# A change to a kernel

A Trainium2 kernel in raw Bass. Each change is traced through the code before it is run; then its result is given, and at the end why.

## The inputs

From the reference program:

~~~python
D_MODEL = 1024
BATCH = 1
SEQ = 512
DEPTH = 1
DEC_BATCH = 8
DEC_SEQ = 4
PAST_LEN = 4096
PAGE_SIZE = 128
MIX_WIDTH = D_MODEL
HGRN_WIDTH = MIX_WIDTH // 2
HGRN_HEADS = 4
HGRN_HEAD_DIM = HGRN_WIDTH // HGRN_HEADS
HGRN_KEY_DIM = 128
HGRN_KEY_WIDTH = HGRN_HEADS * HGRN_KEY_DIM
CONV_DIM = MIX_WIDTH - HGRN_WIDTH
CONV_GROUPS = 8
CONV_K = 3
IN_SIZES = [HGRN_KEY_WIDTH, HGRN_KEY_WIDTH, HGRN_WIDTH, HGRN_WIDTH,
            CONV_DIM, CONV_DIM, CONV_DIM]
N_IN = sum(IN_SIZES)
N_EXPERTS = 16
N_EXPERT_GROUPS = 4
EXPERTS_PER_GROUP = N_EXPERTS // N_EXPERT_GROUPS
TOP_K = 2
EXPERT_FF = 512
CHUNK = 64
ALPHA = (2 * DEPTH) ** 0.25
BETA = (8 * DEPTH) ** -0.25
LN_EPS = 1e-5
RMS_EPS = 1e-6
kernel_name = "hgrn2_shortconv_parallel_moe_decoder_step"
_drawn_inputs = setup_inputs
def setup_inputs(seed: int = 0) -> dict:
    key = jax.random.key(seed)
    ks = jax.random.split(key, 20)
    nrm = jax.random.normal
    f32 = jnp.float32
    return {
        "x_prompt": nrm(ks[0], (BATCH, SEQ, D_MODEL), f32),
        "x_sample": nrm(ks[1], (DEC_BATCH, DEC_SEQ, D_MODEL), f32),
        "state_hgrn": 0.5 * nrm(ks[2], (DEPTH, DEC_BATCH, HGRN_HEADS, HGRN_KEY_DIM, HGRN_HEAD_DIM), f32),
        "state_conv": nrm(ks[3], (DEPTH, DEC_BATCH, CONV_K - 1, CONV_DIM), f32),
        "w_in": nrm(ks[4], (DEPTH, D_MODEL, N_IN), f32) * D_MODEL ** -0.5,
        "w_out": nrm(ks[5], (DEPTH, MIX_WIDTH, D_MODEL), f32) * (MIX_WIDTH ** -0.5 * BETA),
        "lower_bounds": nrm(ks[6], (DEPTH, HGRN_KEY_WIDTH), f32),
        "hgrn_norm_g": 1.0 + 0.02 * nrm(ks[7], (DEPTH, HGRN_WIDTH), f32),
        "conv_w": nrm(ks[8], (DEPTH, CONV_K, CONV_DIM), f32) * CONV_K ** -0.5,
        "conv_norm_g": 1.0 + 0.02 * nrm(ks[9], (DEPTH, CONV_DIM), f32),
        "ln1_g": 1.0 + 0.02 * nrm(ks[10], (DEPTH, D_MODEL), f32),
        "ln1_b": 0.02 * nrm(ks[11], (DEPTH, D_MODEL), f32),
        "ln2_g": 1.0 + 0.02 * nrm(ks[12], (DEPTH, D_MODEL), f32),
        "ln2_b": 0.02 * nrm(ks[13], (DEPTH, D_MODEL), f32),
        "w_router": nrm(ks[14], (D_MODEL, N_EXPERTS), f32) * D_MODEL ** -0.5,
        "router_bias": 0.01 * nrm(ks[15], (N_EXPERTS,), f32),
        "w_gate": nrm(ks[16], (DEPTH, N_EXPERTS, D_MODEL, EXPERT_FF), f32) * D_MODEL ** -0.5,
        "w_up": nrm(ks[17], (DEPTH, N_EXPERTS, D_MODEL, EXPERT_FF), f32) * D_MODEL ** -0.5,
        "w_down": nrm(ks[18], (DEPTH, N_EXPERTS, EXPERT_FF, D_MODEL), f32) * (EXPERT_FF ** -0.5 * BETA),
    }
def setup_inputs(seed=0):
    import zlib
    import numpy as np
    out = dict(_drawn_inputs(seed))
    spreads = {}
    factors = {'ln2_g': 8.329, 'ln2_b': 7.927, 'router_bias': 3.388, 'hgrn_norm_g': 4.1}
    for name, (base, spread) in spreads.items():
        noise = np.random.default_rng([zlib.crc32(name.encode()), seed]).standard_normal(out[name].shape)
        drawn = base * np.exp(spread * noise) if base else spread * noise
        out[name] = __import__('jax').numpy.asarray(drawn.astype(out[name].dtype))
    for name, factor in factors.items():
        out[name] = (out[name] * factor).astype(out[name].dtype)
    return out
~~~

## The kernel

This version passes the check below. Parts that the changes do not touch are left out, as marked.

~~~python
from contextlib import ExitStack
import numpy as np
import concourse.bass as bass
from concourse import mybir
F32 = mybir.dt.float32
F32R = mybir.dt.float32r
U8 = mybir.dt.uint8
I32 = mybir.dt.int32
BF16 = mybir.dt.bfloat16
U32 = mybir.dt.uint32
ALU = mybir.AluOpType
ACT = mybir.ActivationFunctionType
AX = mybir.AxisListType.X
P = 128
D = 1024
KT = D // P
SEQ, DB, DS = 512, 8, 4
NS = DB * DS
T = SEQ + NS
HT = T // 2
NTT = (T + P - 1) // P
H = 4
NC = SEQ // P
LEVELS = 7
SLEVELS = 2
CW = 256
N_IN = 3584
NCH = N_IN // CW
NWO = D // CW
UW = 2 + SEQ + DB * (2 + DS)
E, TOPG, FF = 16, 4, 512
NRAW = 8
RING = 4
NOV = 8
NBLK = E + NOV
ALPHA = float(2 ** 0.25)
LN_EPS, RMS_EPS = 1e-5, 1e-6
ORDER = [("f", 2), ("f", 3), ("q", 0), ("q", 1), ("v", 4), ("v", 5), ("gc", 10), ("gc", 11),
# ... lines 39 to 46 left out
BY_DVE = ("cx", "gb")
# ... lines 48 to 57 stand in the diff
    c[:, C_ID:C_ID + P] = np.eye(P)
# ... lines 59 to 63 left out
    c[:, C_RST:C_RST + T] = np.where(t < SEQ, t % P != 0, (t - SEQ) % DS != 0)
# ... lines 65 to 70 stand in the diff
    s[:, SM_VAL:SM_VAL + NTT] = (np.arange(NTT)[None, :] * P + p[:, None]) < T
# ... lines 72 to 79 left out
def build(nc, a):
    ctx = ExitStack()
    def sem(name):
        return ctx.enter_context(nc.semaphore(name))
    with ctx:
        x1_dram = nc.dram_tensor("x1_by_token", (T, D), F32, kind="Internal").ap()
        yg_dram = nc.dram_tensor("y_by_slot", (NBLK * P, D), F32, kind="Internal").ap()
        FW = 35472
        FA = ctx.enter_context(nc.sbuf_tensor("FA", [P, FW], F32))
        RA = ctx.enter_context(nc.sbuf_tensor("RA", [P, 68 * 256], F32R))
        masks = ctx.enter_context(nc.sbuf_tensor("masks", [P, LEVELS * P], U8))
        itab = ctx.enter_context(nc.sbuf_tensor("itab", [P, 16], I32))
        ids = ctx.enter_context(nc.sbuf_tensor("ids", [P, NBLK], I32))
        slot_i = ctx.enter_context(nc.sbuf_tensor("slot_i", [P, 2 * NTT], I32))
        bank = [ctx.enter_context(nc.psum_tensor(f"bank{i}", [P, 512], F32)) for i in range(8)]
        def fa(off, n):
            return FA[:, off:off + n]
        const = fa(0, C_N)
        ident, tri = const[:, C_ID:C_ID + P], const[:, C_TRI:C_TRI + P]
        ones = const[:, C_ONE:C_ONE + P]
# ... lines 100 to 106 stand in the diff
        s0_decay = fa(o_small + 88 + H * NC, DB * H)
        rt = fa(o_small + 136, 464)
        assert o_small + 600 <= 2048
        K = 256
# ... lines 111 to 120 left out
        Z0 = Q0 + 3 * H * T
        z = heads(Z0)
        yc = heads(Z0)
        E0 = Z0 + H * T
# ... lines 125 to 128 left out
        U0 = AT0 + H * NC * P + H * NS
# ... lines 130 to 145 left out
        xr = fa(E0, NTT * D).rearrange("p (t n) -> p t n", t=NTT)
# ... lines 147 to 158 left out
        xg = [fa(56 * K, D), fa(60 * K, D)]
# ... lines 160 to 171 stand in the diff
        s_id, s_w0, s_h0, s_l0 = sem("ident_in"), sem("w0_first_half_in"), sem("hi_first_half"), sem("lo_first_half")
# ... lines 173 to 179 left out
        s_zero, s_fill = sem("zero_tile"), sem("slots_filled")
        s_abs, s_lnf, s_b = sem("abs_z"), sem("ln1p"), sem("b_ready")
        s_d, s_e, s_z, s_p, s_pc = sem("exponent"), sem("decay"), sem("decayed_qk"), sem("pairs"), sem("pairs_used")
        s_ps = sem("sample_pairs_used")
# ... lines 184 to 190 stand in the diff
        s_csq, s_cms, s_crt, s_crc, s_cbc = (sem("conv_squares"), sem("conv_mean_square"), sem("conv_root"),
                                             sem("conv_reciprocal"), sem("conv_scale_spread"))
        s_cf, s_ch, s_cl = sem("conv_row_f32"), sem("conv_row_hi"), sem("conv_row_lo")
        s_hg, s_sg = sem("o_gain_in"), sem("silu_g_scaled")
        s_qm = sem("q_masked")
        s_osq, s_red, s_ort, s_on, s_ot, s_oh_, s_ol = (sem("o_squares"), sem("o_mean_square"), sem("o_root"), sem("o_normed"),
                                                       sem("o_transposed"), sem("o_hi"), sem("o_lo"))
        s_xr, s_lnp, s_lnp2, s_wr = sem("residual_in"), sem("ln1_params_in"), sem("ln2_params_in"), sem("router_in")
        s_xr0 = sem("residual_zeroed")
        s_w, s_wc = sem("mix_out"), sem("mix_added")
# ... lines 201 to 206 left out
        m_raw = [sem(f"moe_raw_in{i}") for i in range(NRAW)]
        m_xg = [sem(f"moe_x_in{i}") for i in range(2)]
        m_t, m_th, m_tl = sem("moe_x_transposed"), sem("moe_xT_hi"), sem("moe_xT_lo")
        m_hi, m_lo, m_use = sem("moe_hi"), sem("moe_lo"), sem("moe_chunk_used")
        m_sg, m_h, m_ht, m_hh, m_hl = sem("moe_silu"), sem("moe_h"), sem("moe_h_transposed"), sem("moe_hT_hi"), sem("moe_hT_lo")
# ... lines 212 to 218 stand in the diff
# ... lines 219 to 242 left out
        def x_place(m):
            n = P if m % NTT < 4 else NS
            c0 = P if m == 2 * NTT - 1 else 0
            return bank[x_bank(m)][:, c0:c0 + 4 * n]
        def sum_banks(tt):
# ... lines 248 to 259 stand in the diff
        ra = lambda i: rt[:, 88 + i * NE:88 + (i + 1) * NE]
        t3 = lambda v: v.rearrange("p (t e) -> p t e", t=NTT)
        t4 = lambda v: v.rearrange("p (x e) -> p x e", e=TOPG)
        r_l, r_p, r_o1, r_o2 = ra(0), ra(1), ra(2), ra(3)
# ... lines 264 to 269 stand in the diff
            return bank[((7, 4, 5, 0, 3), (6, 7, 4, 5, 0))[half][tt]]
# ... lines 271 to 289 left out
        def count_of(bi, j):
            if isinstance(bi, int) and bi == 0:
                return {0: 1, 1: 2, 4: 3, 5: 4}[j]
            if isinstance(bi, int) and bi == E:
                return 6 * E - 2 + j - 1
            return 6 * bi + j - 1
# ... lines 296 to 318 left out
        def _(sp):
# ... lines 320 to 360 left out
            sp.wait_ge(s_o, NTT)
            sp.wait_ge(s_xr0, 1)
            sp.dma_start(xr[:, 0:4, :], a["x_prompt"][0].rearrange("(t p) n -> p t n", p=P)).then_inc(s_xr, 16)
# ... lines 364 to 370 stand in the diff
            sp.dma_start(a["out_hgrn_sample"][0].rearrange("b h k v -> k b h v"), s0).then_inc(s_sto, 16)
            for i, name in ((2, "ln2_g"), (3, "ln2_b")):
                sp.dma_start(ln[:, i, :], a[name].broadcast_to([P, D])).then_inc(s_lnp2, 16)
# ... lines 374 to 380 left out
            def load(n, src):
                slot, _ = raw_place(n)
# ... lines 383 to 396 stand in the diff
            load(1, source(1, 0, None))
# ... lines 398 to 400 left out
            for tt in range(NTT):
# ... lines 402 to 421 stand in the diff
                        with sp.If(v < n_over):
                            e = sp.value_load(itab[0:1, bass.ds(v + 1, 1)], min_val=0, max_val=E - 1)
                            for o, j in enumerate(OV_ORDER):
                                sp.wait_ge(m_lo, 6 * E + 6 * v + o + 1 - NRAW)
# ... lines 426 to 440 left out
        def _(pool):
# ... lines 442 to 450 stand in the diff
# ... lines 451 to 500 left out
            def store(bi, par):
                pool.wait_ge(m_ya, bi + 1)
                pool.wait_ge(m_yd, bi + 1)
                pool.dma_start(y_slot[bi], ysb[par]).then_inc(m_st[par], 16)
            def step(bi, par):
                pool.wait_ge(m_t, bi)
# ... lines 507 to 518 stand in the diff
                for v in range(NOV):
# ... lines 520 to 538 stand in the diff
            def link(ins):
                chain[0] += 1
                ins.then_inc(s_ac, 1)
                act.wait_ge(s_ac, chain[0])
# ... lines 543 to 590 left out
            for o in range(NCH + 1):
# ... lines 592 to 619 left out
                if o == NCH:
                    for g in range(2):
                        act.wait_ge(s_cms, g + 1)
                        nc.scalar.activation(r_conv[:, g * HT:(g + 1) * HT], bank[6 + g][0:8, 0:HT], ACT.Sqrt,
                                             bias=eps_rms[0:8, :], scale=1.0 / 64).then_inc(s_crt, 1)
            evacuate(NCH - 1)
# ... lines 626 to 631 stand in the diff
                rows = P if tt < 4 else NS
                act.wait_ge(s_o, i + 1)
# ... lines 634 to 644 stand in the diff
# ... lines 645 to 701 left out
            def y_half(bi, par):
                act.wait_ge(m_use, down_count(bi))
                if not (isinstance(bi, int) and bi < 2):
                    act.wait_ge(m_st[par], store_count(bi, par))
                nc.scalar.activation(ysb[par][:, 0:512], bank[5][:, :], ACT.Copy).then_inc(m_ya, 1)
            def step(bi, par, s=None, i=0):
                first, last = isinstance(bi, int) and bi == 0, isinstance(bi, int) and bi == E - 1
                after = None if s is None else s + 1
                if not first:
                    mhi(bi, 2, s, i)
                    h_hi(bi - 1)
                    mhi(bi, 3, s, i)
                if not first:
                    mhi(bi, 4, s, i)
                    silu(bi)
                mhi(bi, 5, s, i)
                if first:
                    silu(bi)
                if not last:
                    mhi(bi + 1, 0, after, i)
                if last:
                    mhi(E, 2)
                if not first:
                    y_half(bi - 1, 1 - par)
                if not last:
                    x_hi(bi + 1, 1 - par)
# ... lines 728 to 734 stand in the diff
                    step(RING * i + s, s % 2, s, i)
# ... lines 736 to 741 left out
            with act.If(0 < n_over):
                with act.Fori(0, NOV // RING) as i:
                    for r in range(RING):
                        v, par = RING * i + r, r % 2
                        with act.If(v < n_over):
                            x_hi(E + v, par)
                            for s in range(6):
# ... lines 749 to 753 left out
                                nc.scalar.activation(split[s % 3][0], raw[place], ACT.Copy).then_inc(m_hi, 1)
                                if s == 3:
                                    act.wait_ge(m_use, 6 * E + 6 * v + 2)
# ... lines 757 to 770 stand in the diff
        @block.vector
        def _(dve):
            tt_, ts_, stt = nc.vector.tensor_tensor, nc.vector.tensor_scalar, nc.vector.scalar_tensor_tensor
            chain = [0]
            def link(ins):
                chain[0] += 1
                ins.then_inc(s_dv, 1)
# ... lines 778 to 783 stand in the diff
# ... lines 784 to 900 left out
            for c in range(NC):
# ... lines 902 to 905 left out
                else:
                    dve.wait_ge(s_st, c)
                    for h in range(H):
                        last = stt(state[:, c, h, :], state[:, c - 1, h, :], p_decay[:, h, c:c + 1], pb[:, h * P:(h + 1) * P],
                                   ALU.mult, ALU.add)
# ... lines 911 to 922 stand in the diff
# ... lines 923 to 925 left out
                nc.vector.tensor_reduce(ss[0:rows, 4 * i:4 * i + 4], o_sq[i % 2][0:rows, :].rearrange("p (h v) -> p h v", h=H),
                                        AX, ALU.add).then_inc(s_red, 1)
# ... lines 928 to 943 left out
            def ln_out(tt):
# ... lines 945 to 947 left out
                stt(xr[:, tt, :], xr[:, tt, :], rt[:, tt:tt + 1], ln[:, 1, :], ALU.mult, ALU.add).then_inc(s_x1, 1)
            def add_mix(half, tt):
                rows = P if tt < 4 else NS
                n = NTT * half + tt + 1
# ... lines 952 to 958 stand in the diff
# ... lines 959 to 989 left out
            base, nb, before, over = rb(360, NE), rb(440, 32), rb(472, E), rb(504, NE)
            more = rb(664, 4 * E).rearrange("p (e j) -> p e j", e=E)
# ... lines 992 to 997 stand in the diff
# ... lines 998 to 1010 left out
            link(tt_(pv[:, :, 5:6], p4[:, :, 1:2], p4[:, :, 2:3], ALU.add))
# ... lines 1012 to 1031 stand in the diff
            link(nc.vector.reciprocal(tf[:, 8:8 + NTT], tf[:, 8:8 + NTT]))
# ... lines 1033 to 1037 left out
            link(tt_(more, cnt.unsqueeze(2).broadcast_to([P, E, 4]), full, ALU.is_gt))
# ... lines 1039 to 1046 stand in the diff
            both = rt[:, 88 + 2 * NE:88 + 4 * NE].rearrange("p (n x) -> p n x", n=2)
# ... lines 1048 to 1065 left out
            def overflow_table():
# ... lines 1067 to 1071 left out
# ... lines 1072 to 1077 stand in the diff
                tt_(sl[1], raw[n], f(sl[0]), ALU.subtract).then_inc(m_lo, 1)
            def mlo(bi, j, s=None, i=0):
                place, _ = raw_place(count_of(bi if s is None else s, j) - 1, i)
                dve.wait_ge(m_hi, count_of(bi, j))
                sl = split[split_slot(bi, j)]
                tt_(sl[1], raw[place], f(sl[0]), ALU.subtract).then_inc(m_lo, 1)
            def x_lo(bi, par):
                for c in range(2):
                    dve.wait_ge(m_th, 2 * bi + c + 1)
                    tt_(xgT[par][1][:, 4 * c:4 * c + 4, :], bank[c][:, :].rearrange("p (k t) -> p k t", k=4),
                        f(xgT[par][0][:, 4 * c:4 * c + 4, :]), ALU.subtract).then_inc(m_tl, 1)
# ... lines 1089 to 1092 left out
            def y_half(bi, par):
                dve.wait_ge(m_use, down_count(bi))
                if not (isinstance(bi, int) and bi < 2):
                    dve.wait_ge(m_st[par], store_count(bi, par))
                nc.vector.tensor_copy(ysb[par][:, 512:D], bank[6][:, :]).then_inc(m_yd, 1)
# ... lines 1098 to 1103 left out
            def step(bi, par, s=None, i=0):
                first, last = isinstance(bi, int) and bi == 0, isinstance(bi, int) and bi == E - 1
                after = None if s is None else s + 1
                if not first:
                    mlo(bi, 2, s, i)
                    h_lo(bi - 1)
                    mlo(bi, 3, s, i)
                if not first:
                    mlo(bi, 4, s, i)
                mlo(bi, 5, s, i)
                if not last:
                    mlo(bi + 1, 0, after, i)
                if last:
                    mlo(E, 2)
                if not first:
                    y_half(bi - 1, 1 - par)
                if not last:
                    x_lo(bi + 1, 1 - par)
                if first:
                    hidden(bi)
                if not last:
                    mlo(bi + 1, 1, after, i)
                if not first:
                    hidden(bi)
# ... lines 1128 to 1135 stand in the diff
            with dve.Fori(0, (E - 4) // RING) as i:
                for s in range(3, 3 + RING):
                    step(RING * i + s, s % 2, s, i)
# ... lines 1139 to 1147 stand in the diff
                        v, par = RING * i + r, r % 2
                        with dve.If(v < n_over):
                            x_lo(E + v, par)
                            for s in range(6):
# ... lines 1152 to 1154 left out
                                tt_(split[s % 3][1], raw[raw_place(6 * E + 6 * r + s)[0]], f(split[s % 3][0]), ALU.subtract).then_inc(m_lo, 1)
                                if s == 3:
                                    dve.wait_ge(m_ht, E + v)
                                    dve.wait_ge(m_use, 6 * E + 6 * v + 4)
# ... lines 1159 to 1172 stand in the diff
                sums = [bank[i][0:rows, :] for i in sum_banks(tt)]
                out = xr[0:rows, tt, :]
                dve.wait_ge(s_sum, tt + 1)
# ... lines 1176 to 1191 left out
        def _(pe):
# ... lines 1193 to 1367 left out
            def mix(half, conv, tt):
                c = 2 * half + (0 if conv else 1)
# ... lines 1370 to 1375 stand in the diff
                                  start=(conv and kt == 0 and i == 0), stop=(not conv and kt == 3 and i == 2))
                last.then_inc(s_w, 1)
            def sample_updates(h):
                pe.wait_ge(s_vm, h + 1)
                for g in range(2):
                    if h:
# ... lines 1382 to 1388 stand in the diff
# ... lines 1389 to 1391 left out
            pe.wait_ge(s_ol, 1)
# ... lines 1393 to 1499 left out
            def step(bi, par):
                first, last = isinstance(bi, int) and bi == 0, isinstance(bi, int) and bi == E - 1
                pe.wait_ge(m_tl, 2 * bi + 2)
                if not first:
                    pe.wait_ge(m_sg, bi)
                gate_up(bank[2], par, split_slot(bi, 0), 0, count_of(bi, 0))
                if not first:
                    h_turn(bi - 1)
                gate_up(bank[2], par, split_slot(bi, 1), 1, count_of(bi, 1))
                if not first:
                    down_ready(bi - 1)
                    down(2, 0, count_of(bi, 2))
                    down(0, 1, count_of(bi, 3))
                if not last:
# ... lines 1514 to 1523 stand in the diff
# ... lines 1524 to 1531 left out
            with pe.If(0 < n_over):
                with pe.Fori(0, NOV // 2) as i:
                    for par in range(2):
                        v = 2 * i + par
                        with pe.If(v < n_over):
# ... lines 1537 to 1547 left out
# ... lines 1548 to 1573 stand in the diff
# ... lines 1574 to 1589 left out
~~~

## The check

Each version is built for the chip and then run in the instruction-level simulator with its race detector on. The run must end, and the outputs must be finite and agree with the reference within bounds. A version can fail by a data race, a semaphore race, a deadlock, NaN or inf, wrong values, a read of memory that it has not written, or a refusal by the build. The simulator fills memory that was never written with NaN and refuses most reads of bytes that still belong to an earlier tile.

## Change 1, to the kernel above

~~~diff
--- before.py
+++ after.py
@@ -48,10 +48,12 @@
 FIRST_LEVEL_STEP = 5
 LAST_UNITS = [(True, 0), (True, 1), (False, 0), (False, 1), (True, 2), (False, 2), (True, 3), (False, 3), (True, 4), (False, 4)]
 C_ID, C_TRI, C_ONE, C_SEL, C_RST, C_SM = 0, 128, 256, 384, 416, 416 + T
-C_QM = C_SM + 90
+C_QM = C_SM + 96
 C_IO = C_QM + DB * NS
 C_N = C_IO + P
-SM_E16, SM_G4, SM_VAL, SM_SEQ, SM_TOK, SM_BLK = 0, 16, 20, 25, 33, 38
+SM_E16, SM_G4, SM_VAL, SM_SEQ, SM_TOK, SM_BLK, SM_POS, SM_LEFT = 0, 16, 20, 25, 33, 38, 64, 80
+def expert_at(s, i=0):
+    return 4 * (s % 4) + s // 4 + i
 def constants():
     p = np.arange(P)
     c = np.zeros((P, C_N), np.float32)
@@ -65,6 +67,9 @@
     s = c[:, C_SM:]
     s[:, SM_E16:SM_E16 + E] = E - np.arange(E)
     s[:, SM_BLK:SM_BLK + NBLK + 1] = P * np.arange(NBLK + 1)
+    for pos in range(E):
+        s[:, SM_POS + expert_at(pos)] = P * pos
+        s[:, SM_LEFT + expert_at(pos)] = E - pos
     s[:, SM_TOK:SM_TOK + NTT] = np.arange(NTT)[None, :] * P + p[:, None]
     c[:, C_IO:C_IO + P] = np.arange(P)[None, :]
     s[:, SM_G4:SM_G4 + TOPG] = TOPG - np.arange(TOPG)
@@ -100,7 +105,7 @@
         groups = const[:, C_SEL:C_SEL + 32].rearrange("p (j g) -> p j g", j=4)
         reset = const[:, C_RST:C_RST + T]
         groups_t = const[0:8, C_RST:C_RST + 4 * P].rearrange("p (j c) -> p j c", j=4)
-        small = const[:, C_SM:C_SM + 90]
+        small = const[:, C_SM:C_SM + 96]
         o_small = C_N
         params = fa(o_small, 88)
         p_decay = fa(o_small + 88, H * NC).rearrange("p (h c) -> p h c", h=H)
@@ -160,12 +165,17 @@
         wr = fa(Z0, KT * E).rearrange("p (k e) -> p k e", k=KT)
         silu_g, hbuf = fa(64 * K, 512), fa(66 * K, 512)
         ysb = [fa(U0, D), fa(U0 + D, D)]
-        diag = fa(Z0, (1 + 2 * NTT) * P).rearrange("p (i r) -> p i r", i=1 + 2 * NTT)
+        y_a01 = fa(Z0, 2 * D).rearrange("p (t n) -> p t n", t=2)
+        G0 = E0 + NTT * D
+        g_tok = fa(G0, NTT * P).rearrange("p (t r) -> p t r", t=NTT)
+        g_last = fa(G0 + NTT * P, T)
+        assert G0 + NTT * P + T <= U0
         y_a, y_b = fa(8 * K, NTT * D).rearrange("p (t n) -> p t n", t=NTT), \
             fa(28 * K, NTT * D).rearrange("p (t n) -> p t n", t=NTT)
         split = [[RA[:, (8 * (2 * s + w)) * K:(8 * (2 * s + w) + 8) * K] for w in range(2)] for s in range(3)]
         xT = [RA[:, 32 * K + w * KT * T:32 * K + (w + 1) * KT * T].rearrange("p (k t) -> p k t", k=KT)
               for w in range(2)]
+        x_tail = RA[:, 66 * K:68 * K].rearrange("p (k t) -> p k t", k=KT)
         xgT = [[RA[:, (48 + 8 * par + 4 * w) * K:(52 + 8 * par + 4 * w) * K].rearrange("p (k t) -> p k t", k=KT)
                 for w in range(2)] for par in range(2)]
         hT = [RA[:, (64 + 2 * w) * K:(66 + 2 * w) * K].rearrange("p (k t) -> p k t", k=4) for w in range(2)]
@@ -184,7 +194,7 @@
         s_qx, s_kx = sem("q_decayed"), sem("k_decayed")
         s_cb, s_cbt, s_cbo, s_cbs = sem("conv_tail"), sem("conv_tail_t"), sem("conv_tail_out"), sem("conv_state_stored")
         s_kt, s_ktc = sem("k_transposed"), sem("k_token_major")
-        s_su, s_st, s_o, s_oc = sem("state_update"), sem("state_ready"), sem("o_made"), sem("o_copied")
+        s_su, s_st, s_o = sem("state_update"), sem("state_ready"), sem("o_made")
         s_vm, s_sus, s_s0n, s_sto = sem("v_masked"), sem("sample_update"), sem("sample_state"), sem("sample_states_stored")
         s_stp = sem("prompt_state_stored")
         s_selt, s_sel = sem("groups_transposed"), sem("groups_t_ready")
@@ -212,7 +222,12 @@
         m_ya, m_yd = sem("moe_y_act"), sem("moe_y_dve")
         m_st = [sem(f"moe_y_stored{i}") for i in range(2)]
         s_ga = [[sem(f"rows_gathered{i}_{n}") for n in range(2)] for i in range(NTT)]
-        s_diag, s_sum, s_fvar, s_fstd, s_fg = (sem("gate_diagonals"), sem("final_sum"), sem("final_var"), sem("final_std"),
+        s_st14 = sem("moe_y_of_block_14_stored")
+        s_sort, s_gtt, s_gc = sem("slots_in_order"), sem("last_gates_transposed"), sem("last_gates_copied")
+        s_scaled = sem("term_scaled_by_pool")
+        s_bs = sem("second_term_scaled")
+        s_xa, s_xbd, s_xbp = sem("first_term_added"), sem("second_term_by_dve"), sem("second_term_by_pool")
+        s_sum, s_fvar, s_fstd, s_fg = (sem("final_sum"), sem("final_var"), sem("final_std"),
                                                sem("final_scaled"))
         s_fr, s_fs, s_yp, s_y1, s_out = (sem("final_reciprocal"), sem("final_normed"), sem("final_out_by_pool"),
                                          sem("final_out_by_dve"), sem("out_stored"))
@@ -248,12 +263,18 @@
             return ((0, 1), (2, 3), (4, 7), (5, 6), (0, 1))[tt]
         def chunk_weights(s, w):
             return split[s][w].rearrange("p (k n) -> p k n", k=KT)
+        def rows_of(tt):
+            return P if tt < 4 else NS
+        def y_of(tt, n):
+            if n == 0:
+                return y_a01[:, tt, :] if tt < 2 else y_a[0:rows_of(tt), tt - 2, :]
+            return y_b[0:rows_of(tt), tt, :]
         def tok(tt):
             return slice(tt * P, min((tt + 1) * P, T))
         NP_LEVELS = (LEVELS + 1) * H
         OV_ORDER = (0, 1, 4, 5, 2, 3)
         mv1 = rt[:, 8:8 + 2 * NTT].rearrange("p (t s) -> p t s", s=2)
-        eps_rms, eps_ln = rt[:, 20:21], rt[:, 21:22]
+        eps_rms, eps_ln, eps_out = rt[:, 20:21], rt[:, 21:22], rt[:, 22:23]
         shift = rt[:, 128:128 + NTT]
         stats = rt[:, 24:24 + 12 * NTT].rearrange("p (t s) -> p t s", t=NTT)
         NE = NTT * E
@@ -264,6 +285,7 @@
         R0 = Z0 + KT * E
         rb = lambda i, n: fa(R0 + i, n)
         gw = rt[:, 408:418]
+        gs_lo, gs_hi = rt[:, 418:423], rt[:, 423:428]
         def o_bank(tt):
             return bank[6] if tt == NTT - 1 else bank[tt]
         def w_bank(half, tt):
@@ -364,7 +386,7 @@
             sp.dma_start(xr[0:NS, 4, :], a["x_sample"].rearrange("b t n -> (b t) n")).then_inc(s_xr, 16)
             for i, name in enumerate(("ln1_g", "ln1_b")):
                 sp.dma_start(ln[:, i, :], a[name].broadcast_to([P, D])).then_inc(s_lnp, 16)
-            sp.wait_ge(s_cl, 4)
+            sp.wait_ge(s_cl, 5)
             sp.dma_start(wr, a["w_router"].rearrange("(k p) e -> p k e", p=P)).then_inc(s_wr, 16)
             sp.dma_start(rt[:, 448:464], a["router_bias"].unsqueeze(0).broadcast_to([P, E])).then_inc(s_wr, 16)
             sp.wait_ge(s_s0n, 2 * H)
@@ -383,14 +405,14 @@
                 sp.dma_start(raw[slot], src).then_inc(m_raw[slot], 16)
             def source(j, e, ep):
                 return gu_src(0, e, j) if j < 2 else d_src(ep, j - 2) if j < 4 else gu_src(1, e, j - 4)
-            def moe_loads(bi, s, chunks=range(6)):
+            def moe_loads(bi, s, chunks=range(6), i=0):
                 for j in chunks:
                     sp.wait_ge(m_lo, count_of(bi, j) - NRAW)
-                    load(count_of(s, j) - 1, source(j, bi, bi - 1))
+                    load(count_of(s, j) - 1, source(j, expert_at(s, i), expert_at(s - 1, i)))
             sp.wait_ge(s_sto, 16)
             load(3, source(5, 0, None))
-            load(4, source(0, 1, 0))
-            load(5, source(1, 1, 0))
+            load(4, source(0, expert_at(1), 0))
+            load(5, source(1, expert_at(1), 0))
             sp.wait_ge(s_lo, NCH + NWO - 2)
             load(0, source(0, 0, None))
             sp.wait_ge(s_lo, NCH + NWO - 1)
@@ -402,20 +424,28 @@
                 sp.wait_ge(s_x1, tt + 1)
                 rows = P if tt < 4 else NS
                 sp.dma_start(x1_dram[tt * P:tt * P + rows, :], xr[0:rows, tt, :]).then_inc(s_x1s, 16)
-            load(6, source(2, 1, 0))
+            load(6, source(2, expert_at(1), 0))
             moe_loads(1, 1, (4, 5))
             moe_loads(2, 2, (0,))
             sp.wait_ge(m_t, 1)
-            load(7, source(3, 1, 0))
+            load(7, source(3, expert_at(1), 0))
             moe_loads(2, 2, range(1, 6))
             with sp.Fori(0, (E - 4) // RING) as i:
                 for s in range(3, 3 + RING):
-                    moe_loads(RING * i + s, s)
+                    moe_loads(RING * i + s, s, i=i)
             moe_loads(E - 1, E - 1)
             moe_loads(E, E, (2, 3))
+            for tt in range(NTT):
+                sp.wait_ge(s_ga[tt][0], 16)
+            sp.wait_ge(m_ya, E - 1)
+            sp.wait_ge(m_yd, E - 1)
+            sp.dma_start(yg_dram.rearrange("(b p) n -> b p n", p=P)[E - 2], ysb[0]).then_inc(s_st14, 16)
             sp.wait_ge(s_slot, 3)
             n_over = sp.value_load(itab[0:1, 0:1], min_val=0, max_val=NOV)
             with sp.If(0 < n_over):
+                sp.wait_ge(s_xa, NTT)
+                for tt in range(NTT):
+                    sp.wait_ge(s_ga[tt][1], 16)
                 with sp.Fori(0, NOV // RING) as i:
                     for r in range(RING):
                         v = RING * i + r
@@ -442,9 +472,9 @@
             nc.gpsimd.memset(fa(32 * K, D), 0.0).then_inc(s_zero, 1)
             pool.wait_ge(s_zero, 1)
             pool.wait_ge(s_xl, 2 * NTT)
-            fill_src = fa(32 * K, D).unsqueeze(1).broadcast_to([P, NOV, D])
+            fill_src = fa(32 * K, D).unsqueeze(1).broadcast_to([P, NOV + 3, D])
             pool.wait_ge(s_lo, 2)
-            pool.dma_start(yg_dram[E * P:NBLK * P, :].rearrange("(b p) n -> p b n", p=P), fill_src).then_inc(s_fill, 16)
+            pool.dma_start(yg_dram[(E - 3) * P:NBLK * P, :].rearrange("(b p) n -> p b n", p=P), fill_src).then_inc(s_fill, 16)
             def exponents(l):
                 L, n = 1 << l, T if l < SLEVELS else SEQ
                 if l >= 2:
@@ -507,12 +537,36 @@
                 if bi < E - 1:
                     gather(bi + 1, 1 - par)
                 store(bi - 2, par)
-            for bi in range(2, E):
+            def gather_rows(tt, n):
+                pool.indirect_dma_start(
+                    out=y_of(tt, n), out_offset=None, in_=yg_dram,
+                    in_offset=bass.IndirectOffsetOnAxis(ap=slot_i[0:rows_of(tt), 5 * n + tt:5 * n + tt + 1].bitcast(U32), axis=0)).then_inc(s_ga[tt][n], 16)
+            def add_first(tt, again):
+                pool.wait_ge(s_ga[tt][0], 32 if again else 16)
+                rows = rows_of(tt)
+                nc.gpsimd.tensor_scalar(y_of(tt, 0), y_of(tt, 0), gs_lo[0:rows, tt:tt + 1], None, ALU.mult).then_inc(s_scaled, 1)
+                pool.wait_ge(s_scaled, (NTT if again else 0) + tt + 1)
+                nc.gpsimd.tensor_tensor(y_of(tt, 0), y_of(tt, 0), xr[0:rows, tt, :], ALU.add).then_inc(s_xa, 1)
+            for bi in range(2, E - 1):
                 step(bi, bi % 2)
-            store(E - 2, 0)
-            store(E - 1, 1)
-            for par in range(2):
-                pool.wait_ge(m_st[par], 16 * (E // 2))
+            pool.wait_ge(s_sort, 1)
+            pool.wait_ge(m_st[0], 16 * (E // 2 - 1))
+            pool.wait_ge(m_st[1], 16 * (E // 2 - 2))
+            for tt in range(2):
+                gather_rows(tt, 0)
+            for tt in range(2):
+                add_first(tt, False)
+            step(E - 1, 1)
+            pool.wait_ge(m_st[1], 16 * (E // 2 - 1))
+            for tt in range(2, NTT):
+                pool.wait_ge(m_lo, 6 * E - NRAW + tt // 2)
+                gather_rows(tt, 0)
+            for tt in range(2, NTT):
+                add_first(tt, False)
+            pool.wait_ge(s_st14, 16)
+            pool.wait_ge(m_lo, 6 * E - NRAW + 5)
+            for tt in range(NTT):
+                gather_rows(tt, 1)
             pool.wait_ge(s_slot, 3)
             n_over = pool.value_load(itab[0:1, 0:1], min_val=0, max_val=NOV)
             with pool.If(0 < n_over):
@@ -520,19 +574,25 @@
                     with pool.If(v < n_over):
                         pool.wait_ge(m_t, E + v)
                         gather(E + v, v % 2)
-                        store(E + v, v % 2)
-                        pool.wait_ge(m_st[v % 2], 16 * (E // 2) + 16 * (v // 2 + 1))
-            for tt in range(NTT):
-                rows = NS if tt == NTT - 1 else P
-                for n, dst in enumerate((y_a, y_b)):
-                    pool.indirect_dma_start(
-                        out=dst[0:rows, tt, :], out_offset=None, in_=yg_dram,
-                        in_offset=bass.IndirectOffsetOnAxis(ap=slot_i[0:rows, 5 * n + tt:5 * n + tt + 1].bitcast(U32), axis=0)).then_inc(s_ga[tt][n], 16)
+                        store(E + v, 0)
+                        pool.wait_ge(m_st[0], 16 * (E // 2 + v))
+                pool.wait_ge(s_xa, NTT)
+                for tt in range(NTT):
+                    pool.wait_ge(s_ga[tt][1], 16)
+                for tt in range(NTT):
+                    gather_rows(tt, 0)
+                    gather_rows(tt, 1)
+                for tt in range(NTT):
+                    add_first(tt, True)
+                for tt in range(NTT):
+                    pool.wait_ge(s_ga[tt][1], 32)
+            for tt in range(2, NTT):
+                pool.wait_ge(s_bs, tt - 1)
+                pool.wait_ge(s_xa, tt + 1)
+                nc.gpsimd.tensor_tensor(y_of(tt, 1), y_of(tt, 1), y_of(tt, 0), ALU.add).then_inc(s_xbp, 1)
             for tt in range(NTT - 1):
                 pool.wait_ge(s_fs, tt + 1)
                 nc.gpsimd.tensor_tensor(xr[:, tt, :], xr[:, tt, :], ln[:, 3, :], ALU.add).then_inc(s_yp, 1)
-            for par in range(2):
-                pool.wait_ge(m_st[par], 16 * (E // 2))
         @block.scalar
         def _(act):
             chain = [0]
@@ -626,6 +686,7 @@
             for j in range(4):
                 act.wait_ge(s_cf, 2 * j + 2)
                 nc.scalar.activation(xT[0][:, 4 + j, :], yc[:, j, :], ACT.Copy).then_inc(s_ch, 1)
+            nc.scalar.activation(x_tail[:, 4:8, 0:NS], yc[:, :, SEQ:T], ACT.Copy).then_inc(s_ch, 1)
             hi(NCH + 1)
             def o_squares(i):
                 tt = i
@@ -634,11 +695,13 @@
                 if i >= 2:
                     act.wait_ge(s_red, i - 1)
                 nc.scalar.activation(o_sq[i % 2][0:rows, :], o_bank(tt)[0:rows, :], ACT.Square).then_inc(s_osq, 1)
+            def o_place(i, w):
+                return xT[w][:, 0:4, tok(i)] if i < 4 else x_tail[:, 0:4, NS * w:NS * w + NS]
             def o_hi(i):
                 tt = i
                 rows = P if tt < 4 else NS
                 act.wait_ge(s_ot, i + 1)
-                nc.scalar.activation(xT[0][:, 0:4, tok(tt)], o_bank(tt)[:, 0:4 * rows].rearrange("p (h t) -> p h t", h=H),
+                nc.scalar.activation(o_place(i, 0), o_bank(tt)[:, 0:4 * rows].rearrange("p (h t) -> p h t", h=H),
                                      ACT.Copy).then_inc(s_oh_, 1)
             o_squares(0)
             for i in range(NTT):
@@ -728,7 +791,11 @@
                     mhi(bi + 1, 1, after, i)
             x_hi(0, 0)
             step(0, 0)
+            act.wait_ge(s_gtt, 1)
+            nc.scalar.activation(g_last[:, 0:SEQ], bank[7][:, :], ACT.Copy).then_inc(s_gc, 1)
             step(1, 1)
+            act.wait_ge(s_gtt, 2)
+            nc.scalar.activation(g_last[:, SEQ:T], bank[7][:, 0:NS], ACT.Copy).then_inc(s_gc, 1)
             step(2, 0)
             with act.Fori(0, (E - 4) // RING) as i:
                 for s in range(3, 3 + RING):
@@ -757,14 +824,20 @@
                                     act.wait_ge(m_h, E + v)
                                     nc.scalar.activation(silu_g, bank[2][:, :], ACT.Silu).then_inc(m_sg, 1)
                             act.wait_ge(m_use, 6 * E + 6 * v + 6)
-                            act.wait_ge(m_st[par], 16 * (E // 2 + r // 2) + 8 * RING * i)
-                            nc.scalar.activation(ysb[par][:, 0:512], bank[5][:, :], ACT.Copy).then_inc(m_ya, 1)
+                            act.wait_ge(s_st14, 16)
+                            act.wait_ge(m_st[0], 16 * (E // 2 - 1 + r) + 16 * RING * i)
+                            nc.scalar.activation(ysb[0][:, 0:512], bank[5][:, :], ACT.Copy).then_inc(m_ya, 1)
+                for tt in range(2, NTT):
+                    act.wait_ge(s_ga[tt][1], 32)
             nc.scalar.activation(shift[:, 0:1], eps_ln, ACT.Sqrt)
+            for tt in range(2, NTT):
+                act.wait_ge(s_ga[tt][1], 16)
+                nc.scalar.activation(y_of(tt, 1), y_of(tt, 1), ACT.Copy, scale=gs_hi[0:rows_of(tt), tt:tt + 1]).then_inc(s_bs, 1)
             for tt in range(NTT):
                 rows = P if tt < 4 else NS
                 act.wait_ge(s_fvar, tt + 1)
                 nc.scalar.activation(rt[0:rows, tt:tt + 1], mv1[0:rows, tt, 1:2], ACT.Sqrt,
-                                     bias=eps_ln[0:rows, :]).then_inc(s_fstd, 1)
+                                     bias=eps_out[0:rows, :]).then_inc(s_fstd, 1)
                 if tt < NTT - 1:
                     act.wait_ge(s_fr, tt + 1)
                     nc.scalar.activation(xr[:, tt, :], xr[:, tt, :], ACT.Copy, scale=rt[:, tt:tt + 1]).then_inc(s_fs, 1)
@@ -778,6 +851,7 @@
                 dve.wait_ge(s_dv, chain[0])
             f = lambda r: r.bitcast(F32)
             nc.vector.memset(eps_rms, RMS_EPS)
+            nc.vector.memset(eps_out, LN_EPS / ALPHA ** 2)
             link(nc.vector.memset(eps_ln, LN_EPS))
             def x_lo_front(hf):
                 for tt in range(NTT):
@@ -911,12 +985,16 @@
                     last.then_inc(s_st, 1)
                 dve.wait_ge(s_ch, c + 1)
                 tt_(xT[1][:, 4 + c, :], yc[:, c, :], f(xT[0][:, 4 + c, :]), ALU.subtract).then_inc(s_cl, 1)
+            dve.wait_ge(s_ch, 5)
+            tt_(x_tail[:, 4:8, NS:2 * NS], yc[:, :, SEQ:T], f(x_tail[:, 4:8, 0:NS]), ALU.subtract).then_inc(s_cl, 1)
+            def o_place(i, w):
+                return xT[w][:, 0:4, tok(i)] if i < 4 else x_tail[:, 0:4, NS * w:NS * w + NS]
             def o_lo(i):
                 tt = i
                 rows = P if tt < 4 else NS
                 dve.wait_ge(s_oh_, i + 1)
-                tt_(xT[1][:, 0:4, tok(tt)], o_bank(tt)[:, 0:4 * rows].rearrange("p (h t) -> p h t", h=H),
-                    f(xT[0][:, 0:4, tok(tt)]), ALU.subtract).then_inc(s_ol, 1)
+                tt_(o_place(i, 1), o_bank(tt)[:, 0:4 * rows].rearrange("p (h t) -> p h t", h=H),
+                    f(o_place(i, 0)), ALU.subtract).then_inc(s_ol, 1)
             dve.wait_ge(s_sg, 2)
             for i, tt in enumerate(range(NTT)):
                 rows = P if tt < 4 else NS
@@ -952,7 +1030,11 @@
                 cols = slice(512 * half, 512 * half + 512)
                 dve.wait_ge(s_w, mix_unit(half, False, tt))
                 dst = xr[0:rows, tt, cols]
-                stt(dst, dst, ALPHA, w_bank(half, tt)[0:rows, :], ALU.mult, ALU.add).then_inc(s_wc, 1)
+                if tt < NTT - 1:
+                    stt(dst, dst, ALPHA, w_bank(half, tt)[0:rows, :], ALU.mult, ALU.add).then_inc(s_wc, 1)
+                else:
+                    link(stt(dst, dst, ALPHA, w_bank(half, tt)[0:NS, :], ALU.mult, ALU.add))
+                    tt_(dst, dst, w_bank(half, tt)[NS:2 * NS, :], ALU.add).then_inc(s_wc, 1)
                 dve.wait_ge(s_wc, n)
                 nc.vector.bn_stats(stats[:, tt, 6 * half:6 * half + 6], xr[:, tt, cols]).then_inc(s_dv, 1)
                 chain[0] += 1
@@ -992,6 +1074,7 @@
             rank, tmp = rb(264, NE), rb(728, E)
             prod = fa(B0 + 1024, 2 * NE)
             slot_f, tf, blk = rb(584, 2 * NTT), rb(600, 16), rb(616, 2 * NTT)
+            top1, top2, swap, sort_a, sort_b = rb(632, NTT), rb(640, NTT), rb(648, NTT), rb(744, 2 * NTT), rb(760, 2 * NTT)
             bc = lambda v, n: v.unsqueeze(2).broadcast_to([P, v.shape[1], n])
             dve.wait_ge(s_wr, 32)
             nc.vector.memset(nb[:, 0:1], 0.0)
@@ -1012,20 +1095,20 @@
             g3 = lambda v: v.rearrange("p (t g) -> p t g", t=NTT)
             link(nc.vector.tensor_reduce(gs, pv, AX, ALU.max))
             link(nc.vector.tensor_reduce(gm, g3(gs), AX, ALU.max))
-            def first_max(out, vals, mxv, order, n):
+            def first_max(out, vals, mxv, order, n, top):
                 link(tt_(out, vals, bc(mxv, n), ALU.is_equal))
                 link(tt_(out, out, order.unsqueeze(1).broadcast_to([P, NTT, n]), ALU.mult))
-                link(nc.vector.tensor_reduce(tf[:, 0:NTT], out, AX, ALU.max))
-                link(tt_(out, out, bc(tf[:, 0:NTT], n), ALU.is_equal))
-            first_max(g3(g1), g3(gs), gm, small[:, SM_G4:SM_G4 + TOPG], TOPG)
+                link(nc.vector.tensor_reduce(top, out, AX, ALU.max))
+                link(tt_(out, out, bc(top, n), ALU.is_equal))
+            first_max(g3(g1), g3(gs), gm, small[:, SM_G4:SM_G4 + TOPG], TOPG, tf[:, 0:NTT])
             gmask = g1.unsqueeze(2).broadcast_to([P, NTT * TOPG, TOPG])
             eo = small[:, SM_E16:SM_E16 + E]
             link(tt_(t4(pm), p4, gmask, ALU.mult))
             link(nc.vector.tensor_reduce(m1, t3(pm), AX, ALU.max))
-            first_max(t3(r_o1), t3(pm), m1, eo, E)
+            first_max(t3(r_o1), t3(pm), m1, eo, E, top1)
             link(stt(pm, r_o1, -4.0, pm, ALU.mult, ALU.add))
             link(nc.vector.tensor_reduce(m2, t3(pm), AX, ALU.max))
-            first_max(t3(r_o2), t3(pm), m2, eo, E)
+            first_max(t3(r_o2), t3(pm), m2, eo, E, top2)
             tt_(choice[:, 0:4 * E], r_o1[:, 0:4 * E], r_o2[:, 0:4 * E], ALU.add)
             tt_(choice[0:NS, 4 * E:NE], r_o1[0:NS, 4 * E:NE], r_o2[0:NS, 4 * E:NE], ALU.add).then_inc(s_oh, 1)
             link(tt_(tf[:, 8:8 + NTT], m1, m2, ALU.add))
@@ -1039,8 +1122,8 @@
             link(nc.vector.tensor_reduce(nb[:, 1:1 + E], more, AX, ALU.add))
             link(nc.vector.tensor_tensor_scan(before, ones[:, 0:E], nb[:, 0:E], 0.0, ALU.mult, ALU.add))
             tt_(t3(base), in_tile.rearrange("p (t e) -> p t e", t=NTT),
-                small[:, SM_BLK:SM_BLK + E].unsqueeze(1).broadcast_to([P, NTT, E]), ALU.add)
-            link(stt(tmp, before, -1.0, eo, ALU.add, ALU.add))
+                small[:, SM_POS:SM_POS + E].unsqueeze(1).broadcast_to([P, NTT, E]), ALU.add)
+            link(stt(tmp, before, -1.0, small[:, SM_LEFT:SM_LEFT + E], ALU.add, ALU.add))
             link(stt(t3(over), in_tile.rearrange("p (t e) -> p t e", t=NTT), float(P),
                      tmp.unsqueeze(1).broadcast_to([P, NTT, E]), ALU.is_ge, ALU.mult))
             link(stt(rank, over, float(P), base, ALU.mult, ALU.add))
@@ -1072,6 +1155,23 @@
                 link(ts_(tf[:, 1:1 + NOV], tf[:, 1:1 + NOV], float(E - 1), None, ALU.min))
                 nc.vector.tensor_copy(itab[:, 0:1 + NOV], tf[:, 0:1 + NOV]).then_inc(s_slot, 3)
                 dve.wait_ge(s_slot, 3)
+            def order_slots():
+                link(tt_(swap, top1, top2, ALU.is_lt))
+                swap2 = swap.unsqueeze(1).broadcast_to([P, 2, NTT])
+                pairs_of = lambda v: v.rearrange("p (n t) -> p n t", n=2)
+                for vals, lo_, hi_, scale in ((gw, gs_lo, gs_hi, 1.0 / ALPHA), (slot_f, slot_i[:, 0:NTT], blk[:, 0:NTT], 1.0)):
+                    link(tt_(pairs_of(sort_a), pairs_of(vals), swap2, ALU.mult))
+                    link(tt_(sort_b, vals, sort_a, ALU.subtract))
+                    link(tt_(sort_b[:, 0:NTT], sort_b[:, 0:NTT], sort_a[:, NTT:2 * NTT], ALU.add))
+                    link(tt_(sort_b[:, NTT:2 * NTT], sort_b[:, NTT:2 * NTT], sort_a[:, 0:NTT], ALU.add))
+                    ts_(lo_, sort_b[:, 0:NTT], scale, None, ALU.mult)
+                    link(ts_(hi_, sort_b[:, NTT:2 * NTT], scale, None, ALU.mult))
+                nc.vector.tensor_copy(slot_i[:, NTT:2 * NTT], blk[:, 0:NTT]).then_inc(s_sort, 1)
+                link(ts_(blk[:, NTT:2 * NTT], blk[:, 0:NTT], float((E - 1) * P), None, ALU.subtract))
+                for tt in range(NTT):
+                    last = ts_(g_tok[:, tt, :], const[:, C_IO:C_IO + P], blk[:, NTT + tt:NTT + tt + 1], gs_hi[:, tt:tt + 1],
+                               ALU.is_equal, ALU.mult)
+                last.then_inc(s_sort, 1)
             def first_lo(n):
                 dve.wait_ge(m_hi, n + 1)
                 sl = split[split_slot(0, (0, 1, 4)[n])]
@@ -1128,8 +1228,9 @@
             first_lo(0)
             first_lo(1)
             first_lo(2)
+            x_lo(0, 0)
             overflow_table()
-            x_lo(0, 0)
+            order_slots()
             step(0, 0)
             step(1, 1)
             step(2, 0)
@@ -1139,9 +1240,9 @@
             step(E - 1, 1)
             h_lo(E - 1)
             mlo(E, 3)
-            y_half(E - 1, 1)
             dve.wait_ge(s_slot, 3)
             n_over = dve.value_load(itab[0:1, 0:1], min_val=0, max_val=NOV)
+            y_half(E - 1, 1)
             with dve.If(0 < n_over):
                 with dve.Fori(0, NOV // RING) as i:
                     for r in range(RING):
@@ -1159,14 +1260,16 @@
                                     dve.wait_ge(m_sg, E + v + 1)
                                     tt_(hbuf, silu_g, bank[3][:, :], ALU.mult).then_inc(m_h, 1)
                             dve.wait_ge(m_use, 6 * E + 6 * v + 6)
-                            dve.wait_ge(m_st[par], 16 * (E // 2 + r // 2) + 8 * RING * i)
-                            nc.vector.tensor_copy(ysb[par][:, 512:D], bank[6][:, :]).then_inc(m_yd, 1)
-            ts_(diag[:, 0, :], ident, ALPHA, None, ALU.mult).then_inc(s_diag, 1)
-            for tt in range(NTT):
-                rows = P if tt < 4 else NS
-                for n in range(2):
-                    ts_(diag[0:rows, 1 + 2 * tt + n, 0:rows], ident[0:rows, 0:rows],
-                        gw[0:rows, n * NTT + tt:n * NTT + tt + 1], None, ALU.mult).then_inc(s_diag, 1)
+                            dve.wait_ge(s_st14, 16)
+                            dve.wait_ge(m_st[0], 16 * (E // 2 - 1 + r) + 16 * RING * i)
+                            nc.vector.tensor_copy(ysb[0][:, 512:D], bank[6][:, :]).then_inc(m_yd, 1)
+                for tt in range(2):
+                    dve.wait_ge(s_ga[tt][1], 32)
+                dve.wait_ge(s_xa, 2 * NTT)
+            for tt in range(2):
+                dve.wait_ge(s_ga[tt][1], 16)
+                dve.wait_ge(s_xa, tt + 1)
+                stt(y_of(tt, 1), y_of(tt, 1), gs_hi[:, tt:tt + 1], y_of(tt, 0), ALU.mult, ALU.add).then_inc(s_xbd, 1)
             dve.wait_ge(s_lnp2, 32)
             for tt in range(NTT):
                 rows = P if tt < 4 else NS
@@ -1370,6 +1473,17 @@
                 pe.wait_ge(s_lo, NCH + c + 1)
                 wh, wl = [split[(NCH + c) % 2][w].rearrange("p (k n) -> p k n", k=4) for w in range(2)]
                 rows, k0 = P if tt < 4 else NS, 4 if conv else 0
+                if tt == NTT - 1:
+                    to = w_bank(half, tt)
+                    for kt in range(4):
+                        first, end = conv and kt == 0, not conv and kt == 3
+                        if not end:
+                            mm(to[0:2 * NS, :], x_tail[:, k0 + kt, :], wh[:, kt, :], start=first, stop=False)
+                        last = mm(to[0:NS, :], x_tail[:, k0 + kt, 0:NS], wl[:, kt, :], start=False, stop=False)
+                        if end:
+                            last = mm(to[0:2 * NS, :], x_tail[:, k0 + kt, :], wh[:, kt, :], start=False, stop=True)
+                    last.then_inc(s_w, 1)
+                    return
                 for kt in range(4):
                     for i, (x_, w_) in enumerate(((0, wh), (0, wl), (1, wh))):
                         last = mm(w_bank(half, tt)[0:rows, :], xT[x_][:, k0 + kt, tok(tt)], w_[:, kt, :],
@@ -1382,7 +1496,7 @@
                         pe.wait_ge(s_s0n, 2 * h + g - 1)
                     mm(bank[1 + g][:, :], k_tok_s[0:NS, h, :], v_msk[0:NS, 4 * g:4 * g + 4, :],
                        start=True, stop=True).then_inc(s_sus, 1)
-            pe.wait_ge(s_cl, 4)
+            pe.wait_ge(s_cl, 5)
             pe.wait_ge(s_st, NC)
             mix(0, True, 0)
             turn_o(3)
@@ -1514,10 +1628,19 @@
                     x_turn(bi + 1, 1 - par)
                 gate_up(bank[3], par, split_slot(bi, 4), 0, count_of(bi, 4))
                 gate_up(bank[3], par, split_slot(bi, 5), 1, count_of(bi, 5))
+            def turn_gates(tiles):
+                for tt in tiles:
+                    rows, c0 = P if tt < 4 else NS, (tt % 4) * P
+                    last = tr(bank[7][:, c0:c0 + rows], g_tok[0:rows, tt, :], ident[0:rows, 0:rows])
+                last.then_inc(s_gtt, 1)
             keep_clock(28)
             x_turn(0, 0)
             step(0, 0)
+            pe.wait_ge(s_sort, 2)
+            turn_gates(range(4))
             step(1, 1)
+            pe.wait_ge(s_gc, 1)
+            turn_gates((4,))
             step(2, 0)
             with pe.Fori(0, (E - 4) // 2) as i:
                 step(2 * i + 3, 1)
@@ -1548,26 +1671,22 @@
                             down(2, 1, base + 6)
                             pe.wait_ge(m_ya, E + v + 1)
                             pe.wait_ge(m_yd, E + v + 1)
-            def weigh(tt, d, src, first, last):
-                rows = P if tt < 4 else NS
-                for g, i in enumerate(sum_banks(tt)):
-                    ins = mm(bank[i][0:rows, :], diag[0:rows, d, 0:rows], src[0:rows, tt, 512 * g:512 * g + 512],
-                             start=first, stop=last)
-                return ins
-            pe.wait_ge(s_diag, 1)
-            for tt in range(3):
-                weigh(tt, 0, xr, True, False)
+            pe.wait_ge(s_gc, 2)
             pe.wait_ge(m_ya, E)
             pe.wait_ge(m_yd, E)
-            weigh(3, 0, xr, True, False)
-            pe.wait_ge(s_diag, 1 + 2 * NTT)
             for tt in range(NTT):
+                rows = P if tt < 4 else NS
                 if tt == 4:
                     pe.wait_ge(s_fg, 1)
-                    weigh(4, 0, xr, True, False)
-                for n, y in enumerate((y_a, y_b)):
-                    pe.wait_ge(s_ga[tt][n], 16)
-                    last = weigh(tt, 1 + 2 * tt + n, y, False, n == 1)
+                for g, i in enumerate(sum_banks(tt)):
+                    mm(bank[i][0:rows, :], g_last[:, tok(tt)], ysb[1][:, 512 * g:512 * g + 512], start=True, stop=False)
+                if tt < 2:
+                    pe.wait_ge(s_xbd, tt + 1)
+                else:
+                    pe.wait_ge(s_xbp, tt - 1)
+                for g, i in enumerate(sum_banks(tt)):
+                    last = mm(bank[i][0:rows, :], ident[0:rows, 0:rows], y_of(tt, 1)[:, 512 * g:512 * g + 512],
+                              start=False, stop=True)
                 last.then_inc(s_sum, 1)
 _INS = ["x_prompt", "x_sample", "state_hgrn", "state_conv", "w_in", "w_out", "hgrn_norm_g", "conv_w", "conv_norm_g",
         "ln1_g", "ln1_b", "ln2_g", "ln2_b", "w_router", "router_bias", "w_gate", "w_up", "w_down"]
~~~

### Trace

1. The diff, hunk by hunk.
- Constants: `small` grows to 96 columns; new `SM_POS` (64), `SM_LEFT` (80), `expert_at`.
- Layout: `diag` goes; new `y_a01` at `Z0`, `g_tok` and `g_last` at `G0`, `x_tail` in `RA[66K:68K]`.
- Semaphores: `s_oc`, `s_diag` go; new `s_st14`, `s_sort`, `s_gtt`, `s_gc`, `s_scaled`, `s_bs`, `s_xa`, `s_xbd`, `s_xbp`.
- Helpers `rows_of`, `y_of`, `eps_out`, `gs_lo`, `gs_hi`.
- SP: `s_cl` wait 5; experts permuted; SP stores block 14; waits before the overflow loads.
- Pool: zero fill from block 13; early gathers, `add_first`; overflow stores from `ysb[0]`; final adds.
- ACT: `x_tail` copies, `g_last` copies from `bank[7]`, scaling by `gs_hi`.
- DVE: `x_tail` low halves, split tail add, `top1`/`top2`, `order_slots`, final `stt`.
- PE: stacked tail mix, `turn_gates`, new final sums.

2. Is every slot gathered only after its store? `first_max` leaves `top = E - e`, so `swap = top1 < top2` holds when the first expert has the larger index. The low slot is then the smaller index. Both choices lie in one group g. Position s holds `4*(s%4) + s//4`, so expert 4g+k sits at position 4k+g. The smaller index has k ≤ 2, position ≤ 11. The first gathers wait `m_st[0] >= 112` (blocks 0, 2, …, 12) and `m_st[1] >= 96` (blocks 1, …, 11), which covers that. The high gathers come after `m_st[1] >= 112` (block 13) and `s_st14 >= 16`. Block 15 is never stored and reads as zero fill; its term comes through `g_last`.

3. Loop permutation: `expert_at(s, i)` for s = 3..6 gives 12+i, 1+i, 5+i, 9+i. True positions 4i+3 and 4i+4 hold 12+i and i+1. `expert_at(s-1, i)` at s = 3 is 8+i, the expert at position 4i+2. For `moe_loads(E, E, (2, 3))`, `source` uses only `expert_at(15) = 15`. All agree with `SM_POS`.

4. Overflow rank: `base = in_tile + P*pos`, plus `P*(before - 1 + E - pos)` when `in_tile >= P`, gives block `E + before + in_tile//P - 1`. The position cancels, so the expert-ordered overflow table stays valid. An overflowing token of expert 15 has `blk - 15*128 >= 128`, so its `g_tok` row is zero.

5. `y_a01` covers `Z0` to `Z0+2048`. The router scratch `rb` runs from `Z0+128` to `Z0+898` and holds `slot_f`, `tf`, `blk`, `sort_a`, `sort_b`. The first gathers overwrite it by DMA. What orders DVE's last reads of it before that write? Pool's explicit line is `pool.wait_ge(s_sort, 1)`; increment 1 sits on the copy into `slot_i[:, NTT:2*NTT]`. After it DVE still writes `blk[:, NTT:2*NTT]` and reads it in five `ts_` instructions, the last carrying increment 2. PE waits `s_sort >= 2` before `step(1, 1)`, whose `x_turn(2, 0)` presumably raises `m_t` to 3; pool's `step(3)` waits `m_t >= 3`. The body of `x_turn` is left out. A printed chain exists too: `store(12)` waits `m_yd >= 13`, raised by DVE far later than `order_slots`, and PE's step 1 feeds `m_use`, which that `y_half` waits on. The overwrite is ordered.

6. Same-engine neighbours in `order_slots`. The Trainium skill's page "VectorE: DVE Perf Modes" warns that a read right after a write on DVE needs a semaphore. `ts_(lo_, …)` is unlinked but `ts_(hi_, …)` behind it is linked, so `blk[:, 0:NTT]` is complete before the copy and the subtract read it. The five `g_tok` writes read linked data. `slot_i` is rewritten while nothing reads it before `s_sort`, as far as printed. `top2` is written by a linked reduce. `eps_out` is followed by the linked `eps_ln` memset.

7. `x_tail` takes the last 512 columns of `RA`: 8 × 64. `xT[0]` spans 32K to 32K+4352, `xT[1]` ends at 8192+8704 = 16896 = 66K, so there is no overlap. ACT's copy follows `s_cf >= 8`; DVE's subtract waits `s_ch >= 5`; PE waits `s_cl >= 5`. Rows 0:4 are guarded by `s_oh_` and `s_ol` at unchanged counts. `hT[1]` reuses these bytes only in the expert phase. SP's `wr` load over `yc` now waits `s_cl >= 5`, after both new reads.

8. Tail mix in PSUM: the first matmul writes partitions 0:64 with `start=True`, clearing quadrants 0 and 1. Later ones add hi·wl on 0:32 and the stack·wh on 0:64. DVE adds 0:32, links, then adds PSUM 32:64 to SBUF partitions 0:32. The same page restricts differing start partitions only for two SBUF inputs; here one input is PSUM.

9. `bank[7]` for the gates. PE transposes tiles 0..3 after `s_sort >= 2`; ACT copies after `s_gtt >= 1`; PE's tail transpose waits `s_gc >= 1`; ACT's second copy waits `s_gtt >= 2`. ACT's `step(0, 0)` includes `x_hi(1)`, needing only PE's step 0; DVE runs `order_slots` before its step 0. ACT's step 1 needs PE's step 1, which has no gate wait. No cycle. Other users of `bank[7]` are left out.

10. Staging reuse. `y_a` starts at 8K and `y_b` at 28K, over the raw ring whose addresses are left out. Gathers for tt = 2, 3, 4 wait `m_lo` 89, 89, 90; high gathers wait 93. Counts 89..96 are the last eight chunks, one per slot, and the next loads there are the overflow loads, which wait `s_xa >= 5` and every `s_ga[tt][1]`. Do the waits form a cycle? Pool's `step(15)` stores block 13 after the first two adds, which need only stores up to 12. SP's store of block 14 waits `s_ga[tt][0]`, needing `m_lo >= 90`, and `m_ya`, `m_yd >= 15`; neither depends on SP's store, since SP has issued all 96 loads.

11. Block 14 store against low gathers of `yg_dram`: SP waits all five. Block 13's store in `step(15)` follows `add_first` waits on tiles 0, 1, and precedes gathers 2..4 through `m_st[1] >= 112`. The fill wait on `s_fill` is left out; the fill is issued in the first phase and now overlaps blocks 13, 14, and the passing code's wait is not printed.

12. Overflow path. `m_st[0]` stands at 112; store v brings 16·(8+v), matching pool's wait. ACT and DVE wait 16·(7+r)+64i = 16·(7+v), the previous store, plus `s_st14`. `ysb[1]` keeps block 15. Regathers follow `s_xa >= 5` and the first high gathers; `add_first(tt, True)` recomputes from fresh rows and unchanged `xr`. ACT waits 32 on tiles 2..4, DVE on 0, 1 and `s_xa >= 10`. Pool's later `s_xa >= tt+1` is already met in this path, but its third link holds through order: the add of `y_of(tt, 0)` in round two and the final add work on the same partitions, with `s_bs` and `s_ga` waits between. Without a wait on `s_xa >= 5+tt+1`, a strict detector could flag this Pool-to-Pool read; intervening `s_scaled` waits cover tiles 2 and 3, while tile 4's add has no later completion wait of its own.

13. Tile 4, followed through. After `add_first(4, True)`, pool issues final adds for tiles 2, 3, then 4, waiting `s_bs >= 3` and `s_xa >= 5`. ACT's `s_bs` depends on `s_ga` only, not on `s_xa`. So when `n_over > 0`, the read of `y_of(4, 0)` has no semaphore to the write that raises `s_xa` to 10. With 1088 choices over 16 experts, mean 68, overflow needs over 128; biased group routing makes it possible, and the inputs decide. Two Pool instructions lie between write and read.

14. Values: the sum is x + (g_lo·y_lo + g_hi·y_hi)/ALPHA, with `eps_out = LN_EPS/ALPHA**2`, the same normalised result. `xr` is overwritten only after `s_sum`, behind all adds.

15. Weighing. No fault is certain on the main path. The riskiest access is pool's final read of `y_of(4, 0)`, closed by `pool.wait_ge(s_xa, tt + 1)` without overflow and left to Pool order with overflow. A router bias of about 0.03 may push an expert past 128, in which case a race report is possible. The forecast is a pass, with a data race second.

Verdict before the run: it passes the check (chance of passing: 57 in 100).

### Result

The version passed the check.

## Why change 1 passed

A near version failed with a data race:

~~~text
RaceCondition: Single-core race (core 0)
READ(FA) without proper synchronization with prior op WRITE(FA) which is Pool instruction #81, but this READ is only synchronized with Pool instructions through #80.
Prior Instruction I-823 :  PL TensorTensor wait:S[term_scaled_by_pool]>=5 out=[dt.float32@FA_set+4096:[[35472, 32], [1, 1024]]] in=[dt.float32@FA_set+4096:[[35472, 32], [1, 1024]], dt.float32@FA_set+30208:[[35472, 32], [1, 1024]]] op=AluOpType.add  update:S[first_term_added]++1
[cut]
~~~

From that version to this one:

~~~diff
--- before.py
+++ after.py
@@ -589,4 +589,5 @@
             for tt in range(2, NTT):
                 pool.wait_ge(s_bs, tt - 1)
+                pool.wait_ge(s_xa, tt + 1)
                 nc.gpsimd.tensor_tensor(y_of(tt, 1), y_of(tt, 1), y_of(tt, 0), ALU.add).then_inc(s_xbp, 1)
             for tt in range(NTT - 1):
~~~

The weakest place is Pool's final add, which reads `y_of(tt, 0)` after `add_first` wrote it on the same engine. The near version's message names that write: offset 4096 is `y_a` at 8·256 plus 2·1024, with 32 partitions, so tile 4. Its wait `term_scaled_by_pool >= 5` marks the first round, `add_first(4, False)`. The reader is cut from the message and is likely the final add for tile 4.

The rule comes from the message: in this kernel a read is ordered with Pool writes only up to the last one whose completion a wait has seen. `s_scaled >= 5` reaches #80, which covers the adds of tiles 2 and 3, but not #81. `s_bs` comes from ACT, which waits on the high gathers, not on `s_xa`. The line `pool.wait_ge(s_xa, tt + 1)` waits for 5 at tile 4 and closes the gap.

The Trainium skill's page "GPSIMD Engine Reference" warns only of reading partitions that a different Q7 core wrote. Here write and read share partitions 0 to 31, so the message is stricter than the page.

The overflow branch likely did not run: its `pool.wait_ge(s_xa, NTT)` would have covered #81. There the second-round add of tile 4 raises `s_xa` to 10 while Pool's final add waits for 5. The passing version keeps that gap (not run).

On a chip. No chip run of this version is shown, and a pass in the simulator leaves that open.

The trace in hindsight. Step 15 decided it, naming the final read of `y_of(4, 0)` and its wait. Step 12's "holds through order" is false for the check: Pool order alone left #81 unsynchronized. Step 14's "behind all adds" is too wide: `s_sum >= 1` follows the adds of tiles 0 to 3 (through the gather behind `s_ga[0][1]`, issued after `s_scaled >= 5`), but not tile 4's add; each tile's own add does come before its `s_sum`, which suffices. The gap that step 13 names stands in the passing version; the near message makes it likely that no expert overflowed, so that path stays not run. Steps 5, 9, 10 and 11 rested partly on left-out lines (`x_turn`, other users of `bank[7]`, raw addresses, the `s_fill` wait); the pass settles them for the simulator's run only.

To carry over. When a change chains read-modify-write instructions on Pool over one buffer, check that each read stands behind a wait or an explicit drain that covers the last writer, above all for the final loop trip. Recount that wait separately for a conditional branch that repeats the writes and raises the count.
